# A change to a kernel

A Trainium2 kernel in raw Bass. Each change is traced through the code before it is run; then its result is given, and at the end why.

## The inputs

From the reference program:

~~~python
D_MODEL = 1024
BATCH = 1
SEQ = 1024
DEPTH = 1
MLA_HEADS = 8
QK_NOPE = 64
QK_ROPE = 32
V_HEAD = 64
Q_LORA = 256
KV_LORA = 128
ROPE_THETA = 10000.0
Q_BLOCK = 128
MLA_WIDTH = MLA_HEADS * V_HEAD
RWKV_HEADS = 8
RWKV_HEAD = 64
RWKV_WIDTH = RWKV_HEADS * RWKV_HEAD
DECAY_LORA = 64
A_LORA = 64
GATE_LORA = 128
GN_EPS = 64e-5
N_BRANCHES = 2
MIX_WIDTH = MLA_WIDTH + RWKV_WIDTH
FFN_HIDDEN = 2816
CONV_WIDTH = 3
NORM_EPS = 1e-6
MLA_COLS = Q_LORA + KV_LORA + QK_ROPE
RWKV_COLS = 3 * RWKV_WIDTH + A_LORA + 2 * DECAY_LORA + 2 * GATE_LORA
GATE_COLS = N_BRANCHES * D_MODEL
IN_COLS = MLA_COLS + RWKV_COLS + GATE_COLS
GLA_HEADS = 4
GLA_DK = 64
GLA_DV = 128
GLA_QK_WIDTH = GLA_HEADS * GLA_DK
GLA_WIDTH = GLA_HEADS * GLA_DV
GATE_RANK = 16
GATE_NORMALIZER = 16.0
CHUNK = 64
CONV_WIDTH_2 = D_MODEL // 2
CONV_GROUPS = 8
CONV_K = 3
MIX_WIDTH_2 = GLA_WIDTH + CONV_WIDTH_2
D_FF = int(math.ceil(8 * D_MODEL / 3 / 256) * 256)
COL_Q = GLA_QK_WIDTH
COL_K = GLA_QK_WIDTH
def setup_inputs(seed=0):
    out = dict(first_inputs(seed))
    for name, value in second_inputs(seed + 1).items():
        if name != "x":
            out[name + "_2"] = value
    return out
def setup_inputs(seed=0):
    import zlib
    import numpy as np
    out = dict(_drawn_inputs(seed))
    spreads = {}
    factors = {'q_a_norm_g': 8.0,
     'kv_a_norm_g': 8.0,
     'qn_norm_g': 8.0,
     'qr_norm_g': 8.0,
     'kn_norm_g': 8.0,
     'kr_norm_g': 8.0,
     'w2': 57.617,
     'ln_x_b': 14.53,
     'ffn_conv_b': 4.086,
     'b_gate_2': 8.0,
     'gla_norm_g_2': 24.45,
     'norm2_g_2': 5.06,
     'norm_f_g_2': 8.028,
     'a0': 6.959,
     'k_k': 5.621,
     'k_a': 5.123,
     'ln_x_g': 5.934,
     'norm_ffn_g': 2.739}
    for name, (base, spread) in spreads.items():
        noise = np.random.default_rng([zlib.crc32(name.encode()), seed]).standard_normal(out[name].shape)
        drawn = base * np.exp(spread * noise) if base else spread * noise
        out[name] = __import__('jax').numpy.asarray(drawn.astype(out[name].dtype))
    for name, factor in factors.items():
        out[name] = (out[name] * factor).astype(out[name].dtype)
    return out
~~~

## The kernel

This version passes the check below. Parts that the changes do not touch are left out, as marked.

~~~python
from contextlib import ExitStack
import math
import numpy as np
import concourse.bass as bass
from concourse import mybir
F32 = mybir.dt.float32
I32 = mybir.dt.int32
ACT = mybir.ActivationFunctionType
ALU = mybir.AluOpType
AX = mybir.AxisListType
P = 128
S = 1024
D = 1024
NT = S // P
FF = 2816
NF = FF // P
EPS = 1e-6
GN_EPS = 64e-5
EH = math.exp(-0.5)
# ... lines 20 to 44 left out
class Eng:
    def __init__(self, sem):
        self.sem, self.n, self.q, self.seen = sem, 0, [], {}
    def wait(self, *toks):
        for t in toks:
            if t is None:
                continue
            if isinstance(t, list):
                self.wait(*t)
            elif self.seen.get(id(t[0]), 0) < t[1]:
                self.seen[id(t[0])] = t[1]
                self.q.append(lambda e, t=t: e.wait_ge(t[0], t[1]))
    def do(self, fn, *toks):
        self.wait(*toks)
        self.n += 1
        self.q.append(lambda e: fn(e).then_inc(self.sem, 1))
        return (self.sem, self.n)
    def quiet(self, fn, *toks):
        self.wait(*toks)
# ... lines 64 to 67 left out
class Slot:
    def __init__(self, sem, ap=None):
        self.sem, self.n, self.ap, self.free = sem, 0, ap, None
    def dma(self, eng, out, in_, *toks):
        eng.wait(*toks)
        self.n += 16
        eng.q.append(lambda e: e.dma_start(out, in_).then_inc(self.sem, 16))
        return (self.sem, self.n)
# ... lines 76 to 85 left out
def program(nc, a, out):
    ctx = ExitStack()
    with ctx:
        nsem = [0]
        def sem(name):
            return ctx.enter_context(nc.semaphore(name))
        def sb(name, n):
            return ctx.enter_context(nc.sbuf_tensor(name, [P, n], F32))
        PE, VE, AE, GE, SP = [Eng(sem(f"s_{n}")) for n in ("pe", "ve", "ae", "ge", "sp")]
        def slot(ap=None):
# ... lines 96 to 109 stand in the diff
        cst["invf"] = CS[:, len(CONST) * P + 2:len(CONST) * P + 18]
        pc = {}
        at = 0
        for n, w in PCOLS:
            pc[n] = PC[:, at:at + w]
            at += w
        def v3(ap, k):
            return ap.rearrange("p (a b) -> p a b", a=k)
        def bc(ap, k):
            return ap.unsqueeze(1).broadcast_to([P, k, ap.shape[1]])
        def bl(ap, k):
            return ap.unsqueeze(2).broadcast_to([P, ap.shape[1], k])
        sc = slot()
        t_cst = sc.dma(SP, CS[:, :], a["cst"])
        t_cst = sc.dma(SP, PC[:, :], a["pcols"])
        ident = cst["ident"]
        bank_free = [None] * 8
        bank_at = [0]
        def acquire(n=1):
            if n == 2 and bank_at[0] % 2:
                bank_at[0] += 1
            b = bank_at[0] % 8
            bank_at[0] += n
            toks = [bank_free[b + i] for i in range(n)]
            return b, toks
# ... lines 135 to 144 stand in the diff
            return r, t
        def mm(o, l, r, start, stop, *toks, mark=False, lax=False):
            f = lambda e: e.matmul(o, l, r, start=start, stop=stop, **({"skip_group_check": True} if lax else {}))
            if mark:
                return PE.do(f, *toks)
            PE.quiet(f, *toks)
        def tr(o, i, *toks, mark=False):
            f = lambda e: e.transpose(o, i, ident)
            if mark:
                return PE.do(f, *toks)
            PE.quiet(f, *toks)
        def act(o, i, f, *toks, **kw):
            return AE.do(lambda e: e.activation(o, i, f, **kw), *toks)
        def tt(o, x, y, op, *toks, eng=None):
            return (eng or VE).do(lambda e: e.tensor_tensor(o, x, y, op), *toks)
# ... lines 160 to 169 left out
        def cp(eng, o, x, *toks):
            if eng is AE:
                return act(o, x, ACT.Copy, *toks)
            return eng.do(lambda e: e.tensor_copy(o, x), *toks)
        def memset(eng, o, v, *toks):
            return eng.do(lambda e: e.memset(o, v), *toks)
        def last(eng):
            return (eng.sem, eng.n) if eng.n else None
        def all_done():
            return [last(e) for e in (PE, VE, AE, GE)]
        def sm(at, n):
            return SM[:, at:at + n]
        def rstd(o, n, eps, *toks):
# ... lines 183 to 189 stand in the diff
            tq = ts(xs, xt, ss, None, ALU.mult, None, tq)
            toks = []
            for h in range(2):
                b, fr = acquire()
# ... lines 194 to 213 stand in the diff
            for h in range(2):
                b, fr = acquire()
                for k in range(8):
                    tk = mm(ps[0:ncol, b, :], w3[:, k, 0:ncol], HT3[:, k, h * 512:(h + 1) * 512],
                            k == 0, k == 7, tw, tok_h, fr, mark=(k == 7))
                res.append((b, tk))
            r.free = tk
            return res
        def tokmajor(src_of, A3, nk, ncols, tok_a, evac):
            for nh in range(ncols):
                for tg in range(2):
                    banks = [acquire() for _ in range(4)]
                    marks = [None] * 4
                    for s in range(nk // 2):
                        r, tw = load_w(src_of(nh, s))
                        w3 = v3(r.ap, 2)
                        for kk in range(2):
                            k = 2 * s + kk
                            for j in range(4):
                                t = tg * 4 + j
                                b, fr = banks[j]
                                lastk = k == nk - 1
                                tk = mm(ps[:, b, :], A3[:, k, t * P:(t + 1) * P], w3[:, kk, :], k == 0, lastk,
                                        tw, tok_a, fr, mark=(lastk or (kk == 1 and j == 3)))
                                if lastk:
                                    marks[j] = tk
                        r.free = tk
                    for j in range(4):
                        release(banks[j][0], evac(tg * 4 + j, nh, ps[:, banks[j][0], :], marks[j]))
        xsl = [slot() for _ in range(NT)]
        t_x = [xsl[t].dma(SP, X[:, t * D:(t + 1) * D], a["x"][t * P:(t + 1) * P, :]) for t in range(NT)]
        A = 0
        MC = AR[:, 0:3328]
# ... lines 247 to 252 left out
        tmpn = [AR[:, 18432:19456], AR[:, 19456:20480]]
        s_m = slot()
        t_wm = s_m.dma(SP, v3(WM, 8), a["w_mla"])
        t_wm = s_m.dma(SP, v3(WUQ, 2), a["w_uq"].rearrange("(k p) n -> p k n", p=P))
        t_wm = s_m.dma(SP, WUKV, a["w_ukv"])
        GB = AR[:, 20480:20480 + 192]
        t_wm = s_m.dma(SP, GB[:, 0:64], a["qn_norm_g"].partition_broadcast(P).rearrange("p a n -> p (a n)"))
        t_wm = s_m.dma(SP, GB[:, 64:96], a["qr_norm_g"].partition_broadcast(P).rearrange("p a n -> p (a n)"))
        t_wm = s_m.dma(SP, GB[:, 96:160], a["kn_norm_g"].partition_broadcast(P).rearrange("p a n -> p (a n)"))
        t_wm = s_m.dma(SP, GB[:, 160:192], a["kr_norm_g"].partition_broadcast(P).rearrange("p a n -> p (a n)"))
        POS = AR[:, 20672:20680].bitcast(I32)
# ... lines 264 to 270 stand in the diff
            b, fr = acquire()
            for k in range(8):
                tk = mm(ps[:, b, 0:416], HT3[:, k, t * P:(t + 1) * P], WM3[:, k, :], k == 0, k == 7, t_h, t_wm, fr,
                        mark=(k == 7))
            te = cp(AE, MC3[:, t, :], ps[:, b, 0:416], tk)
            release(b, te)
        t_mc = te
        SQ = WM
        SQ3 = v3(SQ, 8)
        tq = tt(SQ, MC, MC, ALU.mult, t_mc, tk)
        ss = v3(sm(16, 24), 3)
# ... lines 282 to 286 left out
        tq = ts(ss[:, 2, :], ss[:, 2, :], 1.0 / 32, EPS, ALU.mult, ALU.add, tq3)
        tq = act(sm(16, 24), sm(16, 24), ACT.Sqrt, tq)
        tq = recip(sm(16, 24), sm(16, 24), tq)
        tn = None
        for i, (lo, hi) in enumerate(((0, 256), (256, 384), (384, 416))):
# ... lines 292 to 338 left out
        SQ = AR[:, 0:4096]
# ... lines 340 to 346 left out
        tq = tt(g3(SQn, 0), g3(Q4[:, :, :, 0:64], 0), g3(Q4[:, :, :, 0:64], 0), ALU.mult, t_q, t_kv, tkr, PE_t)
        tq = red(sm(64, 64), g3(SQn, 0), tq)
        SQr = SQ[:, 0:2048].rearrange("p (g d) -> p g d", d=32)
        tq = tt(SQr, g3(Q4[:, :, :, 64:96], 0), g3(Q4[:, :, :, 64:96], 0), ALU.mult, tq)
        tq = red(sm(128, 64), SQr, tq)
        tq = tt(g3(SQn, 0), g3(KV4[:, :, :, 0:64], 0), g3(KV4[:, :, :, 0:64], 0), ALU.mult, tq)
        tq = red(sm(192, 64), g3(SQn, 0), tq)
        ts(sm(64, 64), sm(64, 64), 1.0 / 64, EPS, ALU.mult, ALU.add, tq)
        ts(sm(128, 64), sm(128, 64), 1.0 / 32, EPS, ALU.mult, ALU.add, tq)
        tq = ts(sm(192, 64), sm(192, 64), 1.0 / 64, EPS, ALU.mult, ALU.add, tq)
        tq = act(sm(64, 192), sm(64, 192), ACT.Sqrt, tq)
        tq = recip(sm(64, 192), sm(64, 192), tq)
        qn, qr, kn = g3(Q4[:, :, :, 0:64], 0), g3(Q4[:, :, :, 64:96], 0), g3(KV4[:, :, :, 0:64], 0)
        t1 = tt(qn, qn, bl(sm(64, 64), 64), ALU.mult, tq)
        t2 = tt(qr, qr, bl(sm(128, 64), 32), ALU.mult, tq)
        t3 = tt(kn, kn, bl(sm(192, 64), 64), ALU.mult, tq)
        t1 = tt(qn, qn, bc(GB[:, 0:64], 64), ALU.mult, t1)
        t2 = tt(qr, qr, bc(GB[:, 64:96], 64), ALU.mult, t2)
# ... lines 365 to 384 left out
        KT = [AR[0:96, 17152 + 1024 * i:18176 + 1024 * i] for i in range(2)]
        K96 = AR[:, 19200:19968]
        PB = [AR[:, 1024 * i:1024 * (i + 1)] for i in range(2)]
        PT = [AR[:, 2048 + 1024 * i:3072 + 1024 * i] for i in range(2)]
        OP = [AR[:, 4096 + 1024 * i:5120 + 1024 * i] for i in range(2)]
        OT = [AR[:, 6144 + 1024 * i:7168 + 1024 * i] for i in range(2)]
# ... lines 391 to 480 left out
        for e in (PE, VE, AE, GE):
            e.wait(done)
        U = AR[:, 0:12288]
        U3 = v3(U, 8)
        UL = [AR[:, 12288 + 1024 * i:13312 + 1024 * i] for i in range(4)]
# ... lines 486 to 492 left out
        for dst, src in rows:
# ... lines 494 to 497 left out
        RAW = [X[:, 1100 * i:1100 * i + 1026] for i in range(2)]
# ... lines 499 to 508 left out
        def fin_shift(ft, n, dst, tok):
            s = ft % 2
            for g in range(2):
                b, fr = acquire()
                for j in range(4):
                    tk = tr(ps[:, b, j * P:(j + 1) * P], U2[s][:, (4 * g + j) * P:(4 * g + j + 1) * P], tok, fr,
                            mark=(j == 3))
                te = cp(AE, U3[:, 4 * g:4 * g + 4, ft * P:(ft + 1) * P], v3(ps[:, b, :], 4), tk)
                release(b, te)
            u2_free[s] = tk
# ... lines 519 to 525 stand in the diff
            t1 = act(U1[s][0:n, :], RAW[s][0:n, 1:1025], ACT.Copy, te, tc0, raw_free[s], scale=C0[0:n, ft:ft + 1])
            t2 = stt(U1[s][0:n, :], RAW[s][0:n, 0:1024], pc["mup"][0:n, ft:ft + 1], U1[s][0:n, :], ALU.mult, ALU.add,
                     t1, tz)
            dst = U2[s] if ft < 12 else UL[ft - 12]
            t3 = stt(dst[0:n, :], RAW[s][0:n, 2:1026], pc["mun"][0:n, ft:ft + 1], U1[s][0:n, :], ALU.mult, ALU.add,
                     t2, u2_free[s] if ft < 12 else None)
            raw_free[s] = t3
            if pend:
                fin_shift(*pend.pop())
            if ft < 12:
                pend.append((ft, n, dst, t3))
# ... lines 537 to 547 left out
        RN = sm(300, 64)
# ... lines 549 to 554 left out
        VE.wait(t_u, t3, last(PE))
        VE.wait(t_b)
        for t in range(NT):
            tq = tt(KT0, U3[:, t, 512:1024], KKB, ALU.mult, last(VE))
            tq = tt(KT0, KT0, KT0, ALU.mult, tq)
            tq = red(RN3[:, t, :], v3(KT0, 8), tq)
        tq = act(RN, RN, ACT.Sqrt, tq)
        tq = ts(RN, RN, 1e-12, None, ALU.max, None, tq)
        tq = recip(RN, RN, tq)
# ... lines 564 to 568 left out
        for t in range(NT):
# ... lines 570 to 583 left out
            r_, k_, v_ = U3[:, t, 0:512], U3[:, t, 512:1024], U3[:, t, 1024:1536]
# ... lines 585 to 587 left out
            t2 = stt(tm, aa, -1.0, KAB, ALU.add, ALU.mult, t_a)
            t2 = stt(k2, tm, 1.0, k_, ALU.add, ALU.mult, t2)
# ... lines 590 to 600 left out
            for j, (src, tok) in enumerate(((r_, t_u), (k2, t2), (v_, t_u), (kkn, t1), (bb, t1), (sgf, t_f), (sgb, t_g))):
                tw = ss_.dma(GE, rw_d[t, j], src, tok, fre)
# ... lines 603 to 606 left out
        for d in range(2):
            for i in range(8):
# ... lines 609 to 611 left out
                if i < 7:
                    nx = CT3[:, t + 1 - 2 * d, d * 8:d * 8 + 8].rearrange("p (q c) -> p q c", c=2)[:, :, d]
                    tg = tt(o, rest, nx, ALU.add, te)
                else:
                    tg = cp(VE, o, rest, te)
        t_g = act(GG, GG, ACT.Exp, tg, scale=-EH)
        done = all_done() + list(st_all.values())
# ... lines 619 to 626 stand in the diff
                for x in left:
                    if x[0].shape[1] - x[1] >= n:
                        o = x[0][:, x[1]:x[1] + n]
                        x[1] += n
                        return o
                raise RuntimeError("no room")
            return take
        o_d = a["o_d"]
        o_marks = [{}, {}]
        def stream(d):
# ... lines 637 to 652 stand in the diff
            SS = v3(take(512), 4)
            OB = take(512)
            s_ld, s_o = slot(), slot()
            TC = cst["TCF"] if d == 0 else cst["TCB"]
            sT, iT, sN = ("SU", "IU", "SL") if d == 0 else ("SL", "IL", "SU")
            dN, dT, oN, oT = ("DL", "DU", "OL", "OU") if d == 0 else ("DU", "DL", "OU", "OL")
# ... lines 659 to 664 stand in the diff
                    tk = mm(ps[:, b, h * P:(h + 1) * P], lhs[:, h, :], rhs[:, h, :], True, True, fr, *toks,
                            mark=(h == 3))
                return b, v3(ps[:, b, :], 4), tk
            def apply(lhs, z, *toks):
                b, fr = acquire()
                pv = ps[:, b, :].rearrange("p (c h n) -> p c h n", c=2, h=4)
                for h in range(4):
                    tk = mm(pv[:, :, h, :], lhs[:, h, :], z[:, :, h, :], True, True, fr, *toks, mark=(h == 3))
                return b, pv, tk
            for i in range(8):
                t = i if d == 0 else 7 - i
                for j, (dst, jj) in enumerate(((sg, 5 + d), (r_, 0), (k2, 1), (v_, 2), (kkn, 3), (bb, 4))):
                    t_ld = s_ld.dma(SP, dst, rw_d[t, jj], done, ld_free)
                b, fr = acquire()
                tk = mm(ps[:, b, :], TC, sg, True, True, t_ld, fr, mark=True)
                te = tt(E[2], ps[:, b, :], sg, ALU.subtract, tk)
                t0 = act(E[0], ps[:, b, :], ACT.Exp, te, scale=-EH)
                t1 = act(E[1], ps[:, b, :], ACT.Exp, te, scale=EH)
# ... lines 683 to 730 stand in the diff
                    tX = tt(XA, DT, b4("ident"), ALU.add, tDT)
                    b, pv, tk = batch(DT, Dn, tDT, tDn)
                    t2 = cp(AE, D2, pv, tk)
                    release(b, t2)
                    b, pv, tk = batch(Dn, DT, tDT, tDn)
                    t2T = cp(VE, D2T, pv, tk)
                    release(b, t2T)
                    yield
                    b, pv, tk = batch(D2T, D2, t2, t2T)
                    t4 = cp(AE, D4, pv, tk)
                    release(b, t4)
                    b, pv, tk = batch(D2, D2T, t2, t2T)
                    t4T = cp(AE, D4T, pv, tk)
                    release(b, t4T)
                    b, pv, tk = batch(D2, XA, tX)
# ... lines 746 to 748 left out
                    b, pv, tk = batch(D4T, D4, t4, t4T)
                    t8 = cp(AE, D8, pv, tk)
                    release(b, t8)
                    b, pv, tk = batch(D4, XB, t4, tX2)
                    tX3 = tt(XA, pv, XB, ALU.add, tk)
                    release(b, tX3)
                    yield
                    b, pv, tk = batch(D8, XA, t8, tX3)
                    tX4 = tt(XB, pv, XA, ALU.add, tk)
                    release(b, tX4)
                    yield
                    b, pv, tk = batch(XB, An, tX4, tA)
                    tF = tt(Fn, pv, b4(oN), ALU.mult, tk)
                    release(b, tF)
# ... lines 763 to 775 stand in the diff
                    tF2 = cp(AE, F2, pv, tk)
                    release(b, tF2)
                    b, pv, tk = batch(Fn, FT, tF, tFT)
                    tF2T = cp(VE, F2T, pv, tk)
                    release(b, tF2T)
                    b, pv, tk = apply(FT, ZA, tZ)
                    tZ2 = tt(ZB, pv, ZA, ALU.add, tk)
                    release(b, tZ2)
                    yield
                    b, pv, tk = batch(F2, F2T, tF2, tF2T)
                    tF4T = cp(AE, F4T, pv, tk)
                    release(b, tF4T)
                    b, pv, tk = apply(F2T, ZB, tZ2)
# ... lines 789 to 791 left out
                    b, pv, tk = apply(F4T, ZA, tF4T, tZ3)
# ... lines 793 to 796 left out
                    for h in range(4):
                        lo = 64 * (h % 2)
# ... lines 799 to 841 left out
        for e in (PE, VE, AE, GE):
            e.wait(done)
# ... lines 844 to 857 left out
        VE.wait(t_of)
# ... lines 859 to 901 left out
        for e in (PE, VE, AE, GE, SP):
            e.wait(done)
# ... lines 904 to 909 left out
        for n in range(8):
# ... lines 911 to 913 left out
            for h in range(2):
                s = (2 * n + h) % 2
                hs = slice(512 * h, 512 * h + 512)
# ... lines 917 to 929 left out
                for i, src in enumerate((OAT3, OBT3)):
# ... lines 931 to 936 left out
                    ty.append(te)
                r2.free = tk
                tm = tt(MIX3[:, n, hs], GT[2 * s], GT[2 * s + 1], ALU.add, ty)
                gfree[s] = tm
        t_x1 = {}
        def add_x(t, nh, b, tk):
            xt = X[:, t * D + nh * 512:t * D + nh * 512 + 512]
            te = tt(xt, xt, b, ALU.add, tk, t_xr[t])
# ... lines 945 to 964 stand in the diff
                        release(b, te)
                    t1 = ts(dst, rawf[s][:, 1:1025], pc["cw1"][:, f:f + 1], pc["cb"][:, f:f + 1], ALU.mult, ALU.add, te)
                    t1 = stt(dst, rawf[s][:, 0:1024], pc["cw0"][:, f:f + 1], dst, ALU.mult, ALU.add, t1)
                    t1 = stt(dst, rawf[s][:, 2:1026], pc["cw2"][:, f:f + 1], dst, ALU.mult, ALU.add, t1)
                    fr_raw[s] = t1
                    sg = act(rawf[s][:, 1:1025], dst, ACT.Sigmoid, t1)
                    t1 = tt(dst, dst, rawf[s][:, 1:1025], ALU.mult, sg)
                    fr_raw[s] = t1
                    for h, (b, tk) in enumerate(ub):
                        te = tt(dst[:, 512 * h:512 * h + 512], dst[:, 512 * h:512 * h + 512], ps[:, b, :], ALU.mult, tk, t1)
                        release(b, te)
                else:
                    for h, (b, tk) in enumerate(gb):
                        hs = slice(512 * h, 512 * h + 512)
                        sg = act(rawf[s][:, hs], ps[:, b, :], ACT.Sigmoid, tk, fr_raw[s])
                        t1 = tt(dst[:, hs], rawf[s][:, hs], ps[:, b, :], ALU.mult, sg)
                        release(b, t1)
                        b2, tk2 = ub[h]
# ... lines 983 to 1000 stand in the diff
        OG = AR[:, 12288:16384]
# ... lines 1002 to 1008 stand in the diff
        t_wg = s_g.dma(SP, WAG[:, 384:640], a["b_gate_2"].partition_broadcast(P).rearrange("p a n -> p (a n)"))
        tv2 = [None]
        pre = last(PE)
        def ev2(t, nh, b, tk):
            dst = (QK3, V23, GP3)[nh][:, t, :]
            tv2[0] = cp(AE, dst, b, tk, pre)
            return tv2[0]
        tokmajor(lambda nh, s: a["w_tok2"][nh, s], HT3, 8, 3, t_h, ev2)
        t_qkv = tv2[0]
        PA = OG
        WA3 = v3(WAG[:, 0:128], 8)
# ... lines 1020 to 1027 left out
        for t in range(NT):
            b, fr = acquire()
            tk = mm(ps[:, b, 0:256], PA[0:16, t * P:(t + 1) * P], WAG[0:16, 128:384], True, True, t_pa, fr, mark=True)
            te = tt(ZL3[:, t, :], ps[:, b, 0:256], WAG[:, 384:640], ALU.add, tk, t_wg)
            release(b, te)
        ZT = OG[:, 1024:3072]
        t1 = stt(ZT, ZL, -1.0, ZL, ALU.mult, ALU.max, te)
        t1 = act(ZT, ZT, ACT.Exp, t1, scale=-1.0)
        t1 = act(ZT, ZT, ACT.Ln, t1, bias=1.0)
        t_la = stt(ZL, ZL, 0.0, ZT, ALU.min, ALU.subtract, t1)
        UC = W1[:, 0:1026]
        CC = OG[:, 3072:4096]
# ... lines 1040 to 1054 stand in the diff
            t1 = stt(dst, UC[:, 0:1024], pc["gw0"][:, j:j + 1], dst, ALU.mult, ALU.add, t1)
            uc_free = t1
            for h in range(2):
                hs = slice(512 * h, 512 * h + 512)
                te = tt(dst[:, hs], dst[:, hs], ps[:, cb[h][0], :], ALU.mult, t1, cb[h][1])
                release(cb[h][0], te)
        t_oc = te
        done = all_done()
        for e in (PE, VE, AE, GE):
            e.wait(done)
# ... lines 1065 to 1077 left out
        for t in range(NT):
# ... lines 1079 to 1084 left out
            t0 = act(Eb, ps[:, b, 0:256], ACT.Exp, tk, last(VE), scale=1.0 / 16)
            t1 = act(Enb, ps[:, b, 0:256], ACT.Exp, scale=-1.0 / 16)
            t2 = act(Er, ps[:, b, 256:512], ACT.Exp, scale=1.0 / 16)
# ... lines 1088 to 1108 left out
            for h in range(4):
                lo = 64 * (h % 2)
# ... lines 1111 to 1122 left out
            for c in range(2):
# ... lines 1124 to 1136 left out
                for q in range(2):
                    t1 = tt(tsv[:, q], psv[:, q], bl(cst["BD"][:, 0:128:64], 128), ALU.mult, tk2, t_sg)
# ... lines 1139 to 1141 left out
                               TS[:, q * 256:(q + 1) * 256], ALU.mult, ALU.add, t1, tk, t_gd)
            t_og = cp(AE, OG3[:, t, :], ps[:, bo, :], tk)
            release(bo, t_og)
        RS2 = sm(908, 32)
# ... lines 1146 to 1152 stand in the diff
        t1 = red(RS2, SQ2.rearrange("p (g n) -> p g n", n=128), t1)
        t1 = rstd(RS2, 128, EPS, t1)
        og3 = OG.rearrange("p (g n) -> p g n", n=128)
        t1 = tt(og3, og3, bl(RS2, 128), ALU.mult, t1)
        t1 = tt(og3, og3, bc(GN[:, :], 32), ALU.mult, t1, t_gn)
        t2 = act(SQ2, GP, ACT.Sigmoid, t1)
        t2 = tt(SQ2, SQ2, GP, ALU.mult, t2)
        t2 = tt(OG, OG, SQ2, ALU.mult, t2, t1)
        OGT = AR[:, 4096:8192]
        OGT3 = v3(OGT, 4)
        for t in range(NT):
            b, fr = acquire()
            for p in range(4):
                tk = tr(ps[:, b, p * P:(p + 1) * P], OG3[:, t, p * P:(p + 1) * P], t2, fr, mark=(p == 3))
            te = cp(AE, OGT3[:, :, t * P:(t + 1) * P], v3(ps[:, b, :], 4), tk)
# ... lines 1168 to 1170 left out
                p, k, n = key
                return OGT3[p, k, n] if k < 4 else OC3[p, k - 4, n]
        def add2(t, nh, b, tk):
            xt = X[:, t * D + nh * 512:t * D + nh * 512 + 512]
# ... lines 1175 to 1190 stand in the diff
        SP.wait(t_o)
        SP.wait(t_oa)
        block = ctx.enter_context(nc.Block())
        @block.tensor
        def _(e):
            PE.run(e)
        @block.vector
        def _(e):
            VE.run(e)
        @block.scalar
        def _(e):
            AE.run(e)
        @block.gpsimd
        def _(e):
            GE.run(e)
        @block.sync
        def _(e):
            SP.run(e)
def kernel(**inputs):
# ... lines 1210 to 1213 left out
    def feat(w, n=P):
        return asc(w.reshape(8, P, -1, n).transpose(2, 1, 0, 3).reshape(-1, P, 8 * n))
    def tok(w):
# ... lines 1217 to 1257 left out
    a["rw_d"] = nc.dram_tensor("rw_d", [8, 7, P, 512], F32, kind="Internal").ap()
# ... lines 1259 to 1263 left out
~~~

## The check

Each version is built for the chip and then run in the instruction-level simulator with its race detector on. The run must end, and the outputs must be finite and agree with the reference within bounds. A version can fail by a data race, a semaphore race, a deadlock, NaN or inf, wrong values, a read of memory that it has not written, or a refusal by the build. The simulator fills memory that was never written with NaN and refuses most reads of bytes that still belong to an earlier tile.

## Change 1, to the kernel above

~~~diff
--- before.py
+++ after.py
@@ -96,14 +96,19 @@
             nsem[0] += 1
             return Slot(sem(f"d{nsem[0]}"), ap)
         X = sb("X", 8192)
-        HT = sb("HT", 8192)
-        W = sb("W", 8192)
-        AR = sb("AR", 22528)
+        W = sb("W", 4096)
+        W1 = sb("W1", 2052)
         NCST = len(CONST) * P + 18
         CS = sb("CS", NCST)
         NPC = sum(n for _, n in PCOLS)
         PC = sb("PC", NPC)
         SM = sb("SM", 1024)
+        def region(st, name, n, dt=F32):
+            return st.enter_context(nc.sbuf_tensor(name, [P, n], dt))
+        room = ExitStack()
+        HT = region(room, "HT_1", 8192)
+        AR = region(room, "AR_1", 22528)
+        EX = region(room, "EX_1", 4096)
         ps = ctx.enter_context(nc.psum_tensor("ps", [P, 8, 512], F32))
         cst = {n: CS[:, i * P:(i + 1) * P] for i, n in enumerate(CONST)}
         cst["col"] = CS[:, len(CONST) * P:len(CONST) * P + 2]
@@ -135,10 +140,10 @@
         def release(b, tok, n=1):
             for i in range(n):
                 bank_free[b + i] = tok
-        ring = [slot(W[:, i * 1024:(i + 1) * 1024]) for i in range(8)]
+        ring = [slot(W[:, i * 1024:(i + 1) * 1024]) for i in range(4)]
         ring_at = [0]
         def load_w(src, n=1024):
-            r = ring[ring_at[0] % 8]
+            r = ring[ring_at[0] % 4]
             ring_at[0] += 1
             t = r.dma(SP, r.ap[:, 0:n], src, r.free)
             r.free = None
@@ -183,7 +188,7 @@
             t = ts(o, o, 1.0 / n, eps, ALU.mult, ALU.add, *toks)
             t = act(o, o, ACT.Sqrt, t)
             return recip(o, o, t)
-        def norm_tile(t, gain, xs, ss, tok, xs_free):
+        def norm_tile(t, gain, xs, ss, tok, xs_free, HT, lo):
             xt = X[:, t * D:(t + 1) * D]
             tq = act(xs, xt, ACT.Square, tok, xs_free, accum_out=ss)
             tq = rstd(ss, D, EPS, tq)
@@ -194,20 +199,30 @@
                 for j in range(4):
                     k = 4 * h + j
                     tp = tr(ps[:, b, j * P:(j + 1) * P], xs[:, k * P:(k + 1) * P], tq, fr, t_cst, mark=(j == 3))
-                o = v3(HT[:, :], 8)[:, 4 * h:4 * h + 4, t * P:(t + 1) * P]
-                te = tt(o, v3(ps[:, b, :], 4), bl(gain[:, 4 * h:4 * h + 4], P), ALU.mult, tp)
+                o = v3(HT, 8)[:, 4 * h:4 * h + 4, t * P:(t + 1) * P]
+                gb = bl(gain[:, 4 * h:4 * h + 4], P)
+                if lo is None:
+                    te = tt(o, v3(ps[:, b, :], 4), gb, ALU.mult, tp)
+                    release(b, te)
+                    continue
+                nt = v3(W1[:, 1024:1536], 4)
+                te = tt(nt, v3(ps[:, b, :], 4), gb, ALU.mult, tp, nfree[0])
                 release(b, te)
-                toks.append(te)
+                th = act(o, nt, ACT.Copy, te)
+                te = tt(v3(lo, 8)[:, 4 * h:4 * h + 4, t * P:(t + 1) * P], nt, o.bitcast(F32), ALU.subtract, th)
+                nfree[0] = te
             return te, tp
-        def norm_all(gain, tok_of, tmp, free_ht):
+        nfree = [None]
+        def norm_all(gain, tok_of, tmp, free_ht, HT, lo=None):
             VE.wait(free_ht)
-            fr = [None, None]
+            AE.wait(free_ht)
+            fr = [None] * len(tmp)
             for t in range(NT):
-                te, tp = norm_tile(t, gain, tmp[t % 2], sm(t, 1), tok_of[t], fr[t % 2])
-                fr[t % 2] = tp
+                s = t % len(tmp)
+                te, fr[s] = norm_tile(t, gain, tmp[s], sm(t, 1), tok_of[t], fr[s], HT, lo)
             return te
         HT3 = v3(HT[:, :], 8)
-        def feat(src, ncol, tok_h, n=1024):
+        def feat(src, ncol, tok_h, HT3):
             r, tw = load_w(src)
             w3 = v3(r.ap, 8)
             res = []
@@ -264,7 +279,7 @@
         t_wm = s_m.dma(SP, POS, a["pos"])
         AE.wait(t_cst)
         VE.wait(t_cst)
-        t_h = norm_all(pc["g_mix"], t_x, tmpn, None)
+        t_h = norm_all(pc["g_mix"], t_x, tmpn, None, HT[:, :])
         MC3 = v3(MC, 8)
         WM3 = v3(WM, 8)
         for t in range(NT):
@@ -519,7 +534,7 @@
         for ft in range(16):
             n = 64 if ft == 13 else 128
             s = ft % 2
-            res = feat(a["w_rw"][ft], n, t_h)
+            res = feat(a["w_rw"][ft], n, t_h, HT3)
             for h, (b, tk) in enumerate(res):
                 te = cp(AE, RAW[s][0:n, 1 + 512 * h:513 + 512 * h], ps[0:n, b, :], tk, raw_free[s])
                 release(b, te)
@@ -619,8 +634,7 @@
         for e in (PE, VE, AE, GE):
             e.wait(done)
         GS = [UL[2], UL[3]]
-        spaces = [[AR[:, 0:14336], W[:, 0:3584]], [X[:, 0:8192], AR[:, 16384:22528], W[:, 3584:8192]]]
-        spaces[0][1] = W[:, 0:3584]
+        spaces = [[AR[:, 0:14336], EX[:, 0:4096]], [X[:, 0:8192], AR[:, 16384:22528], W[:, 0:4096]]]
         def allocator(regions):
             left = [[r, 0] for r in regions]
             def take(n):
@@ -637,16 +651,16 @@
             take = allocator(spaces[d])
             LD = take(3072)
             r_, k2, v_, kkn, bb, sg = [LD[:, 512 * j:512 * (j + 1)] for j in range(6)]
+            M4 = take(2048).rearrange("p (h c n) -> p h c n", h=4, c=4)
+            ART = take(1024).rearrange("p (q c n) -> p q c n", q=4, c=2)
+            BT, KT = v3(take(1024), 8), v3(take(1024), 8)
             E = [take(512) for _ in range(3)]
-            At, Rt, Bt, Kt = [take(512) for _ in range(4)]
-            ART = take(1024).rearrange("p (q c n) -> p q c n", q=4, c=2)
-            BT, KT = v3(take(512), 4), v3(take(512), 4)
-            M4 = take(2048).rearrange("p (h c n) -> p h c n", h=4, c=4)
+            Rt, Kt, Bt = E[0], E[1], take(512)
+            Z0 = [take(512).rearrange("p (c h n) -> p c h n", c=2, h=4) for _ in range(2)]
             An, Dn, DT = [v3(take(512), 4) for _ in range(3)]
             D2, D2T, D4, D4T, D8 = [v3(take(512), 4) for _ in range(5)]
             Fn, FT, F2, F2T, F4T = D2, D2T, D4, D4T, D8
             XA, XB = [v3(take(512), 4) for _ in range(2)]
-            AV = v3(take(256), 4)
             zv = lambda z: z.rearrange("p h n -> p (h n)").rearrange("p (c h n) -> p c h n", c=2, h=4)
             ZA, ZB = zv(Dn), zv(DT)
             QT_, PT_ = v3(take(256), 2), v3(take(256), 2)
@@ -659,6 +673,9 @@
             t_s = [memset(GE, SS, 0.0)] * 4
             ld_free, o_free = None, None
             b4 = lambda n: bc(cst[n], 4)
+            for z in (BT, KT):
+                memset(GE, z, 0.0)
+            t_zero = last(GE)
             def batch(lhs, rhs, *toks):
                 b, fr = acquire()
                 for h in range(4):
@@ -683,48 +700,56 @@
                 t2 = act(E[2], E[2], ACT.Exp, te, scale=-EH)
                 release(b, t1)
                 yield
-                pt = [tt(At, kkn, E[2], ALU.mult, t2, t_ld), tt(Rt, r_, E[0], ALU.mult, t0, t_ld),
-                      tt(Bt, bb, E[1], ALU.mult, t1, t_ld, eng=GE), tt(Kt, k2, E[1], ALU.mult, t1, t_ld, eng=GE)]
+                for u in range(2):
+                    c = slice(256 * u, 256 * u + 256)
+                    t_A = tt(Z0[u][:, 0, :, :], v3(kkn[:, c], 4), v3(E[2][:, c], 4), ALU.mult, t2, t_ld)
+                t_B = tt(Bt, bb, E[1], ALU.mult, t1, t_ld, eng=GE)
+                pt = [t_A, tt(Rt, r_, E[0], ALU.mult, t0, t_ld), t_B,
+                      tt(Kt, k2, E[1], ALU.mult, t_B, eng=GE)]
                 tT = []
-                for n, (src, dst) in enumerate(((At, ART[:, :, 0, :]), (Rt, ART[:, :, 1, :]), (Bt, BT), (Kt, KT))):
+                az = lambda p: Z0[p // 2][:, 0, 2 * (p % 2):2 * (p % 2) + 2, :].rearrange("p h n -> p (h n)")
+                for n, (src, dst) in enumerate(((None, ART[:, :, 0, :]), (Rt, ART[:, :, 1, :]), (Bt, BT), (Kt, KT))):
                     b, fr = acquire()
                     for p in range(4):
-                        tk = tr(ps[:, b, p * P:(p + 1) * P], src[:, p * P:(p + 1) * P], pt[n], fr, mark=(p == 3))
-                    te = cp(AE if n % 2 else VE, dst, v3(ps[:, b, :], 4), tk)
+                        tk = tr(ps[:, b, p * P:(p + 1) * P], src[:, p * P:(p + 1) * P] if n else az(p), pt[n], fr,
+                                mark=(p == 3))
+                    if n < 2:
+                        te = cp(AE if n else VE, dst, v3(ps[:, b, :], 4), tk)
+                    else:
+                        eng = AE if n == 3 else VE
+                        cp(eng, dst[0:64, 0::2, :], v3(ps[0:64, b, :], 4), tk, t_zero)
+                        te = cp(eng, dst[64:128, 1::2, :], v3(ps[64:128, b, :], 4))
                     release(b, te)
                     tT.append(te)
                 yield
                 for u in range(2):
                     tM = []
                     for h in range(4):
-                        p, lo = 2 * u + h // 2, 64 * (h % 2)
+                        p = 2 * u + h // 2
                         b, fr = acquire()
-                        rr = ART[lo:lo + 64, p, :, :].rearrange("k c n -> k (c n)")
-                        mm(ps[:, b, 0:256], BT[lo:lo + 64, p, :], rr, True, True, tT, fr)
-                        tk = mm(ps[:, b, 256:512], KT[lo:lo + 64, p, :], rr, True, True, mark=True)
+                        rr = ART[:, p, :, :].rearrange("k c n -> k (c n)")
+                        mm(ps[:, b, 0:256], BT[:, 4 * u + h, :], rr, True, True, tT, fr)
+                        tk = mm(ps[:, b, 256:512], KT[:, 4 * u + h, :], rr, True, True, mark=True)
                         pv = ps[:, b, :].rearrange("p (a c n) -> p a c n", a=2, c=2)
                         mv = M4[:, h, :, :].rearrange("p (a c) n -> p a c n", a=2)
                         ta = tt(mv[:, :, 0, :], pv[:, :, 0, :], bc(cst[sT], 2), ALU.mult, tk)
                         ta = tt(mv[:, :, 1, :], pv[:, :, 1, :], bc(cst[iT], 2), ALU.mult)
                         release(b, ta)
                         tM.append(ta)
-                    (b0, f0), (b1, f1) = acquire(), acquire()
-                    for h in range(4):
-                        p, lo = 2 * u + h // 2, 64 * (h % 2)
-                        b, fr = ((b0, f0), (b1, f1))[h % 2]
-                        tk = mm(ps[:, b, (h // 2) * P:(h // 2 + 1) * P], ART[lo:lo + 64, p, 0, :], BT[lo:lo + 64, p, :],
-                                True, True, fr, mark=(h == 3))
-                    for h in range(2):
-                        b = (b0, b1)[h]
-                        tA = tt(An[:, h::2, :], v3(ps[:, b, 0:256], 2), bc(cst[sN], 2), ALU.mult, tk)
-                        release(b, tA)
+                    b, fr = acquire()
+                    for q in range(2):
+                        h = 4 * u + 2 * q
+                        tk = mm(ps[:, b, 256 * q:256 * q + 256], ART[:, 2 * u + q, 0, :],
+                                BT[:, h:h + 2, :].rearrange("p h n -> p (h n)"), True, True, fr, mark=(q == 1))
+                    tA = tt(An, v3(ps[:, b, :], 4), b4(sN), ALU.mult, tk)
+                    release(b, tA)
                     yield
                     b, fr = acquire()
                     for h in range(4):
                         c = (4 * u + h) * 64
                         tk = mm(ps[:, b, h * 64:(h + 1) * 64], M4[:, h, 2, :], v_[:, c:c + 64], True, True, tM, fr,
                                 mark=(h == 3))
-                    tAV = cp(AE, AV, v3(ps[:, b, 0:256], 4), tk)
+                    tAV = cp(AE, Z0[u][:, 1, :, :], v3(ps[:, b, 0:256], 4), tk)
                     release(b, tAV)
                     tDT = tt(DT, M4[:, :, 0, :], b4(dT), ALU.mult, tM)
                     tDn = tt(Dn, An, b4(dN), ALU.mult, tA)
@@ -763,13 +788,8 @@
                     b, pv, tk = batch(An, XB, tX4, tA)
                     tFT = tt(FT, pv, b4(oT), ALU.mult, tk)
                     release(b, tFT)
-                    b, fr = acquire()
-                    for h in range(4):
-                        c = (4 * u + h) * 64
-                        mm(ps[:, b, h * 64:(h + 1) * 64], XB[:, h, :], At[:, c:c + 64], True, True, fr, tX4)
-                        tk = mm(ps[:, b, 256 + h * 64:320 + h * 64], XB[:, h, :], AV[:, h, :], True, True, tAV,
-                                mark=(h == 3))
-                    tZ = cp(AE, Dn, v3(ps[:, b, :], 4), tk)
+                    b, pv, tk = apply(XB, Z0[u], tX4, tAV, t_A)
+                    tZ = cp(AE, ZA, pv, tk)
                     release(b, tZ)
                     yield
                     b, pv, tk = batch(FT, Fn, tF, tFT)
@@ -945,20 +965,108 @@
             t_x1[t] = te
             return te
         tokmajor(lambda nh, s: a["w_merge"][nh, s], MIX3, 8, 2, tm, add_x)
-        def ffn(wg, wu, wd, tok_h, conv):
-            HA = AR[:, :].rearrange("p (f n) -> p f n", f=NF)
+        def ffn(no, gain, wg, wu, wd, conv):
+            st = ExitStack()
+            FR = mybir.dt.float32r
+            HH = region(st, f"HH_{no}", 8192, FR)[:, :]
+            HL = region(st, f"HL_{no}", 8192, FR)[:, :]
+            HAB = region(st, f"HA_{no}", 12 * 1024)
+            WS = region(st, f"WS_{no}", 4096, FR)
+            SA = region(st, f"SA_{no}", 2048, FR)
+            tok_h = norm_all(gain, t_x1, [W1[:, 0:1024]], [last(PE), last(VE), last(AE), last(GE)], HH, HL)
+            HH3, HL3 = v3(HH, 8), v3(HL, 8)
+            HA = HAB[:, :].rearrange("p (f n) -> p f n", f=12)
+            split_at = [0]
+            split_free = [None, None]
+            def split(src):
+                r, tw = load_w(src)
+                s = split_at[0] % 2
+                split_at[0] += 1
+                hi, lo = WS[:, s * 2048:s * 2048 + 1024], WS[:, s * 2048 + 1024:s * 2048 + 2048]
+                t1 = act(hi, r.ap, ACT.Copy, tw, split_free[s])
+                t2 = tt(lo, r.ap, hi.bitcast(F32), ALU.subtract, t1)
+                r.free = t2
+                return s, hi, lo, t2
+            ahead = []
+            todo = []
+            def next_split():
+                if len(ahead) < 1 and todo:
+                    ahead.append(split(todo.pop(0)))
+                x = ahead.pop(0)
+                if todo:
+                    ahead.append(split(todo.pop(0)))
+                return x
+            def three(o, ah, al, bh, bl_, first, lst, *toks):
+                mm(o, ah, bl_, first, False, *toks)
+                mm(o, al, bh, False, False)
+                return mm(o, ah, bh, False, lst, mark=lst)
+            def featr():
+                s, wh, wl, tw = next_split()
+                wh, wl = v3(wh, 8), v3(wl, 8)
+                res = []
+                for h in range(2):
+                    hs = slice(h * 512, h * 512 + 512)
+                    b, fr = acquire()
+                    for k in range(8):
+                        tk = three(ps[:, b, :], wh[:, k, :], wl[:, k, :], HH3[:, k, hs], HL3[:, k, hs], k == 0, k == 7,
+                                   tw, tok_h, fr)
+                    res.append((b, tk))
+                split_free[s] = tk
+                return res
+            def down(f0, nf, tok_a):
+                sa_free = [None, None]
+                for tg in range(2):
+                    for nh in range(2):
+                        banks = [acquire() for _ in range(4)]
+                        marks = [None] * 4
+                        for q in range(nf // 2):
+                            s, wh, wl, tw = next_split()
+                            wh, wl = v3(wh, 2), v3(wl, 2)
+                            for kk in range(2):
+                                k = 2 * q + kk
+                                x = k % 2
+                                src = HA[:, k, tg * 512:tg * 512 + 512]
+                                ah, al = SA[:, x * 1024:x * 1024 + 512], SA[:, x * 1024 + 512:x * 1024 + 1024]
+                                t1 = act(ah, src, ACT.Copy, tok_a, sa_free[x])
+                                t1 = tt(al, src, ah.bitcast(F32), ALU.subtract, t1)
+                                for j in range(4):
+                                    b, fr = banks[j]
+                                    lk = k == nf - 1
+                                    o = ps[:, b, :]
+                                    js = slice(j * P, (j + 1) * P)
+                                    mm(o, ah[:, js], wl[:, kk, :], k == 0, False, t1, tw, fr)
+                                    mm(o, al[:, js], wh[:, kk, :], False, False)
+                                    m = mm(o, ah[:, js], wh[:, kk, :], False, lk, mark=(lk or j == 3))
+                                    if lk:
+                                        marks[j] = m
+                                sa_free[x] = m
+                            split_free[s] = m
+                        for j in range(4):
+                            t = tg * 4 + j
+                            xt = X[:, t * D + nh * 512:t * D + nh * 512 + 512]
+                            te = tt(xt, xt, ps[:, banks[j][0], :], ALU.add, marks[j])
+                            t_x1[t] = te
+                            release(banks[j][0], te)
+            for f0, nf in ((0, 12), (12, 10)):
+                for f in range(f0, f0 + nf):
+                    todo += [wg[f], wu[f]]
+                todo += [wd[nh, f0 // 2 + q] for tg in range(2) for nh in range(2) for q in range(nf // 2)]
             rawf = [W1[:, 0:1026], W1[:, 1026:2052]]
+            AE.wait(last(VE), last(PE))
             fr_raw = [None, None]
             fr_s = [None, None]
             if conv:
                 for i in range(2):
-                    memset(VE, rawf[i][:, 0:1], 0.0, last(PE), last(AE))
+                    memset(VE, rawf[i][:, 0:1], 0.0, last(PE), last(AE), last(VE))
                     tz = memset(VE, rawf[i][:, 1025:1026], 0.0)
+            ha_free = None
             for f in range(NF):
                 s = f % 2
-                gb = feat(wg[f], P, tok_h)
-                ub = feat(wu[f], P, tok_h)
-                dst = HA[:, f, :]
+                gb = featr()
+                ub = featr()
+                dst = HA[:, f % 12, :]
+                if f == 12:
+                    VE.wait(ha_free)
                 if conv:
                     for h, (b, tk) in enumerate(gb):
                         te = cp(AE, rawf[s][:, 1 + 512 * h:513 + 512 * h], ps[:, b, :], tk, fr_raw[s])
@@ -983,18 +1091,20 @@
                         te = tt(dst[:, hs], dst[:, hs], ps[:, b2, :], ALU.mult, tk2, t1)
                         release(b2, te)
                     fr_raw[s] = te
-            t_act = te
-            def add(t, nh, b, tk):
-                xt = X[:, t * D + nh * 512:t * D + nh * 512 + 512]
-                te = tt(xt, xt, b, ALU.add, tk)
-                t_x1[t] = te
-                return te
-            tokmajor(lambda nh, s: wd[nh, s], HA, NF, 2, t_act, add)
-        W1 = sb("W1", 2052)
+                if f == 11:
+                    down(0, 12, te)
+                    ha_free = [last(PE), last(VE), last(AE)]
+            down(12, 10, te)
+            st.close()
+        room.close()
+        ffn(1, pc["g_ffn"], a["w_fg"], a["w_fu"], a["w_fd"], True)
+        room = ExitStack()
+        HT = region(room, "HT_2", 8192)
+        AR = region(room, "AR_2", 22528)
+        EX = region(room, "EX_2", 1024)
+        HT3 = v3(HT[:, :], 8)
         tmpx = [W1[:, 0:1024], W1[:, 1024:2048]]
-        t_h = norm_all(pc["g_ffn"], t_x1, tmpx, last(PE))
-        ffn(a["w_fg"], a["w_fu"], a["w_fd"], t_h, True)
-        t_h = norm_all(pc["g_n1"], t_x1, tmpx, last(PE))
+        t_h = norm_all(pc["g_n1"], t_x1, tmpx, [last(PE), last(VE), last(AE)], HT[:, :])
         QK = AR[:, 0:4096]
         V2 = AR[:, 4096:8192]
         GP = AR[:, 8192:12288]
@@ -1002,7 +1112,7 @@
         OC = AR[:, 16384:20480]
         ZL = AR[:, 20480:22528]
         QK3, V23, GP3, OG3, OC3, ZL3 = [v3(r, k) for r, k in ((QK, 8), (V2, 8), (GP, 8), (OG, 8), (OC, 4), (ZL, 8))]
-        WAG = sb("WAG", 128 + 256 + 256)
+        WAG = EX[:, 0:640]
         s_g = slot()
         t_wg = s_g.dma(SP, v3(WAG[:, 0:128], 8), a["w_a"])
         t_wg = s_g.dma(SP, WAG[0:16, 128:384], a["w_gate_up"])
@@ -1040,15 +1150,15 @@
         tz = memset(VE, UC[:, 0:2], 0.0, last(PE))
         uc_free = None
         for j in range(4):
-            cc = feat(a["w_cv"][4 + j], P, t_h)
-            ch = feat(a["w_cv"][8 + j], P, t_h)
+            cc = feat(a["w_cv"][4 + j], P, t_h, HT3)
+            ch = feat(a["w_cv"][8 + j], P, t_h, HT3)
             for h in range(2):
                 hs = slice(512 * h, 512 * h + 512)
                 te = cp(AE, CC[:, hs], ps[:, cc[h][0], :], cc[h][1], uc_free)
                 release(cc[h][0], te)
                 te = tt(UC[:, 2 + 512 * h:514 + 512 * h], CC[:, hs], ps[:, ch[h][0], :], ALU.mult, te, ch[h][1], uc_free)
                 release(ch[h][0], te)
-            cb = feat(a["w_cv"][j], P, t_h)
+            cb = feat(a["w_cv"][j], P, t_h, HT3)
             dst = OC3[:, j, :]
             t1 = ts(dst, UC[:, 2:1026], pc["gw2"][:, j:j + 1], None, ALU.mult, None, te, tz)
             t1 = stt(dst, UC[:, 1:1025], pc["gw1"][:, j:j + 1], dst, ALU.mult, ALU.add, t1)
@@ -1146,7 +1256,7 @@
         done = all_done()
         for e in (PE, VE, AE, GE):
             e.wait(done)
-        GN = sb("GN", 128)
+        GN = EX[:, 640:768]
         t_gn = s_g.dma(SP, GN[:, :], a["gla_norm_g_2"].partition_broadcast(P).rearrange("p a n -> p (a n)"))
         SQ2 = AR[:, 0:4096]
         t1 = act(SQ2, OG, ACT.Square)
@@ -1175,16 +1285,17 @@
             t_x1[t] = tt(xt, xt, b, ALU.add, tk)
             return t_x1[t]
         tokmajor(lambda nh, s: a["w_out"][nh, s], Two(), 8, 2, te, add2)
-        t_h = norm_all(pc["g_n2"], t_x1, tmpx, last(PE))
-        ffn(a["w_fg2"], a["w_fu2"], a["w_fd2"], t_h, False)
-        NFB = HT[:, 0:1024]
+        room.close()
+        ffn(2, pc["g_n2"], a["w_fg2"], a["w_fu2"], a["w_fd2"], False)
+        FN = sb("FN", 3072)
+        NFB = FN[:, 0:1024]
         s_f = slot()
-        t_nf = s_f.dma(SP, NFB, a["norm_f"].partition_broadcast(P).rearrange("p a n -> p (a n)"), last(PE))
+        t_nf = s_f.dma(SP, NFB, a["norm_f"].partition_broadcast(P).rearrange("p a n -> p (a n)"), all_done())
         s_out = slot()
         for t in range(NT):
             xt = X[:, t * D:(t + 1) * D]
             ss = sm(940 + t, 1)
-            tq = act(HT[:, 1024 + 1024 * (t % 2):2048 + 1024 * (t % 2)], xt, ACT.Square, t_x1[t], last(AE), last(PE), accum_out=ss)
+            tq = act(FN[:, 1024 + 1024 * (t % 2):2048 + 1024 * (t % 2)], xt, ACT.Square, t_x1[t], last(AE), last(PE), accum_out=ss)
             tq = rstd(ss, D, EPS, tq)
             tq = stt(xt, xt, ss, NFB, ALU.mult, ALU.mult, tq, t_nf)
             t_o = s_out.dma(SP, out[t * P:(t + 1) * P, :], xt, tq)
~~~

### Trace

1. Hunks in order.
   - Buffers: W shrinks to 4096 and W1 (2052) moves to the top. HT_1, AR_1 and EX_1 go on an ExitStack `room`.
   - Ring: 8 slots become 4.
   - `norm_tile`/`norm_all`: destination HT and optional `lo` passed in; single tmp allowed; `nt` in W1[:,1024:1536].
   - `feat`: takes HT3.
   - Streams: `spaces` use EX and W; BT/KT become [P,8,128] zero-padded; Rt, Kt alias E[0], E[1]; Z0 replaces At/AV; An uses one bank; `apply` makes the first Z.
   - `ffn`: own regions HH, HL, HAB, WS, SA, float32r splits, two `down` passes.
   - Room 2: HT_2, AR_2, EX_2; WAG and GN become slices of EX_2.
   - Tail: FN holds the final norm data.

2. Space in words. Room 1 is 8192+22528+4096 = 34816. The ffn regions are 8192+8192+12288+4096+2048 = 34816. Room 2 is 31744. The fixed part is X 8192 + W 4096 + W1 2052 + SM 1024 = 15364 plus CS and PC, so the peak is 50180+CS+PC. The passing code held 8192·3+22528+1024+2052+640+128 = 50948+CS+PC. The peak falls by 768 words, and it fits.

3. Stream allocator. LD 3072, M4 2048, ART 1024 and BT+KT 2048 make 8192. E 1536, Bt 512, Z0 1024 and An/Dn/DT 1536 reach 12800. Five D tiles reach 15360, XA/XB 16384, QT_/PT_ 16896, SS and OB 17920. For d=0, AR fills exactly at 14336 (after D4), and 3584 land in EX. For d=1, X fills at 8192, AR at 6144, and W takes 3584. No "no room".

4. Zero padding: does BT hold the right head? Head 4u+h is pair p=2u+h//2. `dst[0:64, 0::2, :]` puts pair p's lower half in slot 2p, and `dst[64:128, 1::2, :]` puts the upper half in slot 2p+1. Slot 4u+h is therefore correct, and the other 64 partitions stay at the GE memset, which the copies waited for through `t_zero`. `An` from `BT[:, h:h+2, :]` gives columns 256q..256q+255, heads 2q and 2q+1. The shapes match.

5. Aliases: could Kt=E[1] be overwritten while Bt still reads it? `tt(Kt, k2, E[1], ALU.mult, t_B, eng=GE)` waits for Bt. On the next trip AE rewrites E[1] only after `te`, which waits on the TC matmul. MATMULs complete in program order, as the Trainium skill's TensorE page states, so earlier PE reads are finished. Lines 799 to 841 are left out; whether they read the old E contents cannot be seen.

6. `apply(XB, Z0[u], tX4, tAV, t_A)` writes psum as (c h n). ZA is Dn seen as (c h n), the same flat layout that the removed block produced. `az(p)` is 128 contiguous columns of Z0. This matches.

7. ffn norm. `AE.wait(free_ht)` and `VE.wait(free_ht)` cover PE, VE, AE and GE, so HH, HL and W1 are free. `nt` is rewritten only after `nfree[0]`. Before rawf reuses W1, `AE.wait(last(VE), last(PE))` stands. Ordered.

8. Split buffers. Split 0 goes to slot 0 and split 1 to slot 1. Split 2 waits `split_free[0]`, which the consumer of 0 has set by then. `todo` holds 24+24+20+20 = 88 items, in the same tg, nh, q order as `down`. The last split, 87, goes to slot 1. The second `down` starts with `sa_free` None, but AE has since waited on later PE marks in the gate evacuation, so SA is safe.

9. HA reuse at f=12: `VE.wait(ha_free)` holds last PE, VE and AE after the first `down`. VE alone writes HA. Residual adds in the second `down` wait on PE marks that follow the earlier VE work. Closed. The precision scheme sums hi·lo, lo·hi and hi·hi, dropping only lo·lo.

10. Room 2 takes the bytes that ffn 1 has just freed at construction time. Counted from the shared base, HH spans 0–8192, HL to 16384, HAB to 28672, WS to 32768, SA to 34816. HT_2 spans 0–8192, AR_2 to 30720, EX_2 30720–31744. EX_2 is thus WS[2048:3072], which is `hi` of split slot 1. HT_2 writes are guarded by norm_all. Who guards EX_2?

11. Its first writers are `t_wg = s_g.dma(SP, v3(WAG[:, 0:128], 8), a["w_a"])` and the two DMAs after it. None carries a token. `norm_all` adds its `free_ht` waits on VE and AE only, never on SP. `st.close()` and `room.close()` queue no instruction.

12. What has SP waited for by then? Its last queue entry before this is the load of item 87, guarded by `r.free` of item 83, four loads earlier. So SP can issue the WAG DMA immediately after issuing load 87. Split 87 is `act(hi, r.ap, ACT.Copy, tw, split_free[s])`, with hi = WS[:,2048:3072], and needs load 87's data. PE then reads that `hi`, and item 85's `hi` in the same bytes may still be in use. No semaphore orders the WAG write (WAG[:,0:128] is WS[:,2048:2176]) against either. Before the change, WAG was its own tensor, so no wait was needed.

13. Could a load's completion close it? Even if load 87 were complete, it would precede AE's write rather than follow it. AE's and PE's accesses to that slot come after everything SP has waited for. The gap holds on every schedule.

14. Remaining places. GN is loaded through the same queue into EX[:,640:768] after further ring loads have waited on room-2 work. ffn 2 enters through waits on four engines, with WAG's readers already past. FN's load takes `all_done()`, the kind of token the WAG loads lack.

15. Weighing: the streams, padding, splits and space trace clean on the printed lines. The certain fault is the unordered DMA into EX_2 over live WS bytes, at the boundary between ffn 1 and the second block. If undetected it could also corrupt w_a or the last down-projection weights, but the race detector should report it first. The forecast is a data race.

Verdict before the run: it fails with a data race (chance of passing: 6 in 100).

### Result

The version failed with a data race.

~~~text
RaceCondition: Single-core race (core 0)
READ(WS_1) without proper synchronization with prior op WRITE(EX_2) that updates d26 to 16, but this READ only waited on d26 >= 0. The prior op is SDMA packets on HWDGE queue of SP (qSPDynamicHW) engines 0,1,2,3,4,5,6,7,8,9,10,11,12,13,14,15 (#283 on engine 0).
Prior Instruction I-24466 :  SP DMACopy out=[dt.float32@EX_2_set:[[1024, 128], [1, 128]]] in=[dt.float32@in_w_a_set:[[128, 128], [1, 128]]] queue=qSPDynamicHW mode=Copy oob_is_err=True cce_op=AluOpType.bypass single_packet=False ant_dge_precooked=True  update:S[d26]+=16
Current Instruction I-10945 :  PE Matmult out=[dt.float32@ps_set+1024:[[4096, 128], [1, 512]]] in=[dt.float32r@WS_1_set+2048:[[4096, 128], [1, 512]], dt.float32r@SA_1_set+512:[[2048, 128], [1, 128]]] start_tensor_calc=False stop_tensor_calc=False tile_size=(128, 128) tile_position=(0, 0) 
~~~

## Trying a fix

Steps 10 to 12 found this. WRITE(EX_2) from `in_w_a_set`, raising d26 to 16, is the tokenless first WAG load; the READ at WS_1+2048, with SA_1+512 as `al`, is the `al`·`wh` matmul of `down`. SP needs a wait on ffn 1's last users.

~~~diff
--- before.py
+++ after.py
@@ -1115,5 +1115,5 @@
         WAG = EX[:, 0:640]
         s_g = slot()
-        t_wg = s_g.dma(SP, v3(WAG[:, 0:128], 8), a["w_a"])
+        t_wg = s_g.dma(SP, v3(WAG[:, 0:128], 8), a["w_a"], all_done())
         t_wg = s_g.dma(SP, WAG[0:16, 128:384], a["w_gate_up"])
         t_wg = s_g.dma(SP, WAG[:, 384:640], a["b_gate_2"].partition_broadcast(P).rearrange("p a n -> p (a n)"))
~~~

SP now waits for all four compute engines past ffn 1 before its first EX_2 write. The later WAG loads and the GN load stand behind that wait in SP's order. The norm work waited for needs no later load, so no deadlock arises, and no space is added. The remaining risk is a hidden fault in the second block or ffn 2, or the values of the float32r splits. Chance of passing: 80 in 100.

The patched version passed the check.

The run confirms the cure: with `all_done()` on the first load the race is gone and the check finds no other fault behind it; the patched version was not run on a chip. The wait covers more than needed, since it also holds the WAG loads, and the ring loads that follow them on SP, behind the room 2 `norm_all`. The later WAG loads and the GN load need no token of their own.

## Why change 1 failed

The deciding rule is from the Trainium skill's architecture page: engines run in parallel and synchronize only through semaphores, so closing a region orders nothing. Before the change `WAG` was a tensor of its own, and no earlier bytes needed a wait. A chip could be harmed likewise: `w_a` bytes could serve as down-projection weights (not run).

The trace in hindsight. Steps 10 to 12 decided it, and they hold: the overlap of EX_2 with WS[2048:3072], the WAG DMAs without a token, and SP's last wait, which rests on `r.free` of item 83. Recounted: 34816, 31744, 50180 against 50948, 17920 per stream, 88 split items. Step 5 says openly that lines 799 to 841 are left out. Step 14 is right about GN: ring loads queued on SP before it wait on PE work of room 2. The pass of the patched version does not test this, since the GN load also stands behind the new wait there.

To carry over. When a change closes a region and opens new ones over the same bytes, check the first writer of each new tensor on every queue, DMA issuers included: a wait placed on the compute engines does not hold back a DMA on SP.
